# A change to a kernel

A Trainium2 kernel in Tile. Each change is traced through the code before it is run; then its result is given, and at the end why.

## The inputs

From the reference program:

~~~python
D_MODEL = 1024
BATCH = 1
SEQ = 512
DEPTH = 2
CTX_LEN = 256
GRID_W = 64
HEAD_DIM = 64
ROPE_THETA = 10000.0
QBLK = 128
EPS = 1e-6
A_HEADS = (D_MODEL // 2) // HEAD_DIM
A_KV_HEADS = A_HEADS // 4
A_WIDTH = A_HEADS * HEAD_DIM
B_WIDTH = D_MODEL - A_WIDTH
CONV_WIDTH = 31
AB_IN = A_WIDTH + 2 * A_KV_HEADS * HEAD_DIM + 2 * B_WIDTH
C_HEADS = (D_MODEL // 2) // HEAD_DIM
C_KV_HEADS = C_HEADS // 4
C_WIDTH = C_HEADS * HEAD_DIM
WINDOW = 128
D_WIDTH = D_MODEL - C_WIDTH
POOL_SIZES = (2, 4, 8, 16)
POOL_GROUP_WIDTH = D_WIDTH // len(POOL_SIZES)
CD_IN = C_WIDTH + 2 * C_KV_HEADS * HEAD_DIM + D_WIDTH
N_EXPERT_GROUPS = 4
EXPERTS_PER_GROUP = 8
N_EXPERTS = N_EXPERT_GROUPS * EXPERTS_PER_GROUP
TOP_K_INNER = 2
D_EXPERT = D_MODEL // 2
MOE_BLOCK = 128
kernel_name = 'hybrid_dit_gqa_conformer_swa_pool_hmoe'
~~~

The reference program's inputs, by name, type and shape:

~~~text
x: float32 [1, 512, 1024]
c: float32 [1, 1024]
ctx: float32 [1, 256, 1024]
c_ctx: float32 [1024]
mod_w: float32 [2, 1024, 6144]
mod_b: float32 [2, 6144]
ln1_g: float32 [2, 1024]
ln2_g: float32 [2, 1024]
w_in_ab: float32 [1, 1024, 1792]
w_out_ab: float32 [1, 1024, 1024]
q_norm_a: float32 [1, 64]
k_norm_a: float32 [1, 64]
conv_w: float32 [1, 31, 512]
conv_b: float32 [1, 512]
conv_ln_g: float32 [1, 512]
conv_ln_b: float32 [1, 512]
w_in_cd: float32 [1, 1024, 1280]
w_out_cd: float32 [1, 1024, 1024]
q_norm_c: float32 [1, 64]
k_norm_c: float32 [1, 64]
sink_c: float32 [1, 8]
pool_w: float32 [1, 4, 128, 128]
pool_scale: float32 [1, 512]
rt_grp_w: float32 [2, 1024, 4]
rt_grp_b: float32 [2, 4]
rt_exp_w: float32 [2, 1024, 32]
rt_exp_b: float32 [2, 32]
ex_gate: float32 [2, 32, 1024, 512]
ex_up: float32 [2, 32, 1024, 512]
ex_down: float32 [2, 32, 512, 1024]
~~~

## The kernel

This version passes the check below. Parts that the changes do not touch are left out, as marked.

~~~python
from contextlib import ExitStack
import concourse.bass as bass
import concourse.tile as tile
from concourse import mybir
from concourse._compat import with_exitstack
F32 = mybir.dt.float32
F32R = mybir.dt.float32r
BF = mybir.dt.bfloat16
I32 = mybir.dt.int32
AF = mybir.ActivationFunctionType
OP = mybir.AluOpType
AX = mybir.AxisListType
PE = mybir.EngineType.PE
POOL = mybir.EngineType.Pool
COMPUTE = [PE, mybir.EngineType.Activation, mybir.EngineType.DVE, POOL]
SP_ONLY = [mybir.EngineType.SP]
D = 1024
KT = D // 128
NX, NC = 512, 256
XT, CT = NX // 128, NC // 128
NTK = NX + NC
TT = XT + CT
EPS = 1e-6
NE, NG, EPG, FE = 32, 4, 8, 512
POOLS = (2, 4, 8, 16)
TAPS = 31
PTAPS = 11
GAP = TAPS // 2
SEP = GAP + 1
CW = NX + SEP + NC
BIG = 1.0e6
NEG = -1.0e30
BLK = 64
# ... lines 34 to 41 stand in the diff
                    ("cos", XT * 32), ("sin", XT * 32), ("r4", 4), ("r32", 32), ("p", 1), ("half", 1), ("half32k", 1),
                    ("blk", MAXOVF), ("lev", 10), ("icnt", 4 * 32)):
        cols[name] = (off, n)
        off += n
    return cols, off
CONST, NCONST = const_layout()
@with_exitstack
def hybrid_dit_kernel(ctx: ExitStack, tc: tile.TileContext, a, out, dbg=None):
    nc = tc.nc
    dbg = dbg or {}
    def dump(name, ap):
        if name in dbg:
            nc.gpsimd.dma_start(dbg[name], ap)
    keep = ctx.enter_context(tc.tile_pool(name="keep", bufs=1))
    psum = ctx.enter_context(tc.tile_pool(name="psum", bufs=1, space=bass.MemoryType.PSUM))
    dram = ctx.enter_context(tc.tile_pool(name="dram", bufs=1, space=bass.MemoryType.DRAM))
    ctx.enter_context(tc.manual_schedule())
    def pool_of(name, side="left"):
        return tc.tile_pool(name=name, bufs=1, side=side, reuse_waits="tile")
    def sm(name="sm", shape=(128, 512), dt=F32):
        return psum.tile(list(shape), dt, tag="sm", name=name, bufs=4)
    def big(name="big"):
        return psum.tile([128, 1024], F32, tag="big", name=name, bufs=2)
    class Pages:
        def __init__(self):
            self.free, self.held = [], {}
        def add(self, pool, name, n):
            self.free += [(pool, f"{name}{i}") for i in range(n)]
        def drop(self, pool):
            assert not any(p[0] is pool for _, p in self.held.values())
            self.free = [p for p in self.free if p[0] is not pool]
        def new(self, name, dt=F32, shape=(128, PAGE), pools=None):
            i = next(i for i, p in enumerate(self.free) if pools is None or p[0] in pools)
            pool, tag = place = self.free.pop(i)
            t = pool.tile(list(shape), dt, tag=tag, name=name, bufs=1)
            self.held[id(t)] = (t, place)
            return t
        def done(self, tiles):
            for t in tiles:
                self.free.append(self.held.pop(id(t))[1])
    pages = Pages()
    pages.add(keep, "R", 16)
    def load(src, n=4, pools=None, queue=nc.sync):
        w = [pages.new("w", pools=pools) for _ in range(n)]
        for i in range(n):
            queue.dma_start(w[i], src[i])
        return w
    Xs = {}
    def X(t):
        return Xs[t]
    def x_tiles(*ts):
        if 0 in ts:
            xa = keep.tile([128, XT, D], F32, tag="X0", name="X0", bufs=1)
            Xs.update((t, xa[:, t, :]) for t in range(XT))
        for t in range(XT, TT):
            if t in ts:
                Xs[t] = keep.tile([128, D], F32, tag=f"X{t}", name=f"X{t}", bufs=1)
# ... lines 99 to 122 left out
    def xsrc(t):
        return a["x"][t * 128:(t + 1) * 128, :] if t < XT else a["ctx"][(t - XT) * 128:(t - XT + 1) * 128, :]
    def tok(t):
        return slice(t * 128, (t + 1) * 128)
    def gemv(l, ch, w):
        ps = sm("mps")
# ... lines 129 to 133 left out
        pages.done(w)
        rows = keep.tile([128, 512], F32, tag="mrows", name="mrows", bufs=1)
        nc.vector.tensor_copy(rows, ps)
        def finish():
# ... lines 138 to 140 left out
            nc.vector.tensor_tensor(modT[:, l, ch * 4:ch * 4 + 4, :], pt[:, 0:8].rearrange("p (b r) -> p b r", r=2),
                                    mbT[:, l, ch * 4:ch * 4 + 4, None].to_broadcast([128, 4, 2]), OP.add)
        return finish
    def scale_cols(l, which):
        t = keep.tile([128, KT, 2], F32, tag=f"A{which}", name=f"A{which}")
        j = 8 if which == 0 else 32
        nc.vector.scalar_tensor_tensor(t, modT[:, l, j:j + 8, :], 1.0,
                                       lnT[:, which, l, :, None].to_broadcast([128, KT, 2]), OP.add, OP.mult)
        return t
    rowD = [{n: dram.tile([2, D], F32, name=f"row{n}{l}") for n in ("g1", "A2", "B2", "g2")} for l in range(2)]
    def mod_rows(l, name, src):
        ps = sm("gps")
        nc.tensor.transpose(ps[0:16, 0:128], src.rearrange("p k r -> p (k r)"), ident)
        g = keep.tile([16, 128], F32, tag="grow", name="grow", bufs=1)
        nc.vector.tensor_copy(g, ps[0:16, 0:128])
        for r in range(2):
            nc.sync.dma_start(rowD[l][name][r].rearrange("(k n) -> k n", n=128), g[r:r + 15:2, :])
    biasD = [dram.tile([2, 36], F32, name=f"bias{l}") for l in range(2)]
    def router_bias(l):
        ps = sm("bps")
# ... lines 161 to 165 left out
        nc.sync.dma_start(lbias, biasD[l].rearrange("(o r) n -> o r n", o=1).to_broadcast([128, 2, 36]))
    def row_bcast(l, name, r, dst):
        nc.sync.dma_start(dst, rowD[l][name][r:r + 1, :].to_broadcast([128, D]))
# ... lines 169 to 174 left out
    def square_sum(work, src, junk):
        ss = work.tile([128, 1], F32, tag="ss", name="ss", bufs=4)
        nc.scalar.activation(junk, src, AF.Square, accum_out=ss)
        return ss
    def rstd_of(work, src, junk):
        return rpow(work, square_sum(work, src, junk), 1, 1.0 / D)
    class Split:
# ... lines 182 to 187 left out
        def high(self, t):
            hi = pages.new("wh", F32R)
            nc.scalar.activation(hi, t, AF.Copy)
            self.parts[0].append(hi)
        def low(self, t, eng=nc.vector):
            lo = pages.new("wl", F32R)
            eng.tensor_tensor(lo, t, self.parts[0][len(self.parts[1])].bitcast(F32), OP.subtract)
            self.parts[1].append(lo)
            pages.done([t])
# ... lines 197 to 200 left out
        def done(self):
            for p in self.parts:
                pages.done(p)
    rope = {}
    def rope_tables(l, pool):
        for i, nm in ((2 * l, "q"), (2 * l + 1, "k")):
            for fn in ("cos", "sin"):
                t = pool.tile([128, XT, 64], F32, name=f"rope_{nm}_{fn}")
                src = C(fn).rearrange("p (t d) -> p t d", t=XT)
                g = gains[:, i, :]
                if fn == "cos":
                    for h in range(2):
                        nc.gpsimd.tensor_tensor(t[:, :, h * 32:(h + 1) * 32], src,
                                                g[:, None, h * 32:(h + 1) * 32].to_broadcast([128, XT, 32]), OP.mult)
                else:
                    nc.vector.scalar_tensor_tensor(t[:, :, 0:32], src, -1.0,
                                                   g[:, None, 32:64].to_broadcast([128, XT, 32]), OP.mult, OP.mult)
                    nc.gpsimd.tensor_tensor(t[:, :, 32:64], src,
                                            g[:, None, 0:32].to_broadcast([128, XT, 32]), OP.mult)
                rope[nm, fn] = t
    def qk_norm(l, t, ps, withq, v, work, room=None, fill=lambda n: None):
        n0 = 8 if withq else 0
        nh = n0 + 2
        src = ps[:, 512 - 64 * n0:640].rearrange("p (h d) -> p h d", d=64)
        if room is None:
# ... lines 226 to 233 left out
        nc.scalar.activation(t1[:, :nh, :], src, AF.Square)
        nc.scalar.activation(v[:, t, :], ps[:, 640:768], AF.Copy)
        ss = work.tile([128, 10], F32, tag="qss", name="qss", bufs=2)
        nc.vector.tensor_reduce(ss[:, :nh], t1[:, :nh, :], AX.X, OP.add)
        rs = rpow(work, ss[:, :nh], nh, 1.0 / 64)
        fill(2)
        nc.vector.tensor_tensor(qn[:, :nh, :], src, rs[:, :nh, None].to_broadcast([128, nh, 64]), OP.mult)
        return lambda mid=lambda: None: qk_rotate(l, t, n0, qn, W, mid)
    def qk_rotate(l, t, n0, qn, W, mid):
# ... lines 243 to 246 left out
        if t < XT:
            for o, n, nm in parts:
                co, si = rope[nm, "cos"][:, t, :], rope[nm, "sin"][:, t, :]
                nc.gpsimd.tensor_tensor(t1[:, o:o + n, :], qn[:, o:o + n, :], co[:, None, :].to_broadcast([128, n, 64]), OP.mult)
                for d in range(2):
                    nc.vector.tensor_tensor(t2[:, o:o + n, d * 32:d * 32 + 32], qn[:, o:o + n, 32 - d * 32:64 - d * 32],
                                            si[:, None, d * 32:d * 32 + 32].to_broadcast([128, n, 32]), OP.mult)
            mid()
            nc.vector.tensor_tensor(qn[:, :nh, :], t1[:, :nh, :], t2[:, :nh, :], OP.add)
        else:
            for o, n, nm in parts:
                g = gains[:, 2 * l + (0 if nm == "q" else 1), :]
                nc.gpsimd.tensor_tensor(qn[:, o:o + n, :], qn[:, o:o + n, :], g[:, None, :].to_broadcast([128, n, 64]), OP.mult)
            mid()
        kn = qn[:, n0:nh, None, :].to_broadcast([128, 2, 2, 64])
# ... lines 262 to 265 left out
        if withq:
            nc.vector.tensor_tensor(qs[:, :, 1, :].bitcast(F32R), qn[:, 0:8, :], qs[:, :, 0, :], OP.subtract)
        nc.vector.tensor_tensor(ks[:, :, 2:4, :].bitcast(F32R), kn, ks[:, :, 0:2, :], OP.subtract)
        return qs, ks
    def qk_trans(t, parts, QS, KS):
        qs, ks = parts
        pq = []
        if qs is not None:
# ... lines 274 to 282 left out
    class Attention:
        def __init__(self, l, work, units, QS, KS, v, oT, extra, between=lambda i: None):
# ... lines 285 to 320 left out
        def out(self, j, t):
            if t // 2 not in self.oT:
                self.oT[t // 2] = pages.new("oT", shape=(128, 2, 4, 128))
            return self.oT[t // 2][:, t % 2, j, :]
        def scores(self, u):
            l, j, t = self.l, u["j"], u["t"]
            if t >= XT:
                lat, k0 = [], 512
            elif l == 0:
                lat, k0 = list(range(XT)), 0
            else:
                lat = list(range(max(t - 1, 0), min(t + 1, XT - 1) + 1))
                k0 = 512 - 128 * len(lat)
            u["keys"] = lat + list(range(XT, TT))
# ... lines 335 to 337 left out
            masked = [(i, m) for i, m in ((t - 1, 0), (t + 1, 1)) if l == 1 and t < XT and i in lat]
            for h in range(2):
                for dst, src, w in spans:
                    for p in range(2):
                        nc.tensor.matmul(S[h][:, dst:dst + w], self.QS(t)[:, 2 * j + h, :], self.KS[:, 2 * h + p, src:src + w],
# ... lines 343 to 349 left out
        def maxi(self, u, h):
            nm = u["nm"][:, h:h + 1]
            nc.vector.tensor_reduce(nm, u["S"][h][:, u["span"]], AX.X, OP.max, negate=True)
# ... lines 353 to 360 left out
        def norm(self, u, h):
            n, den, rd = 768 - u["span"].start, u["den"][:, h:h + 1], u["rd"][:, h:h + 1]
            if self.l == 1:
                nc.vector.tensor_tensor(den, den, u["es"][:, h:h + 1], OP.add)
            nc.vector.reciprocal(rd, den)
            if h:
                nc.gpsimd.tensor_scalar(u["P"][h][:, :n], u["P"][h][:, :n], rd, 1.0, op0=OP.mult, op1=OP.mult)
            else:
                nc.vector.tensor_scalar(u["P"][h][:, :n], u["P"][h][:, :n], rd, None, op0=OP.mult)
        def trans(self, u):
            nk = len(u["keys"])
            u["tp"] = []
            u["pT"] = self.work.tile([128, 12, 128], F32, tag="pT", name="pT", bufs=2)
            for c0 in range(0, 2 * nk, 4):
                ps = sm("ptp")
                n = min(4, 2 * nk - c0)
                for c in range(c0, c0 + n):
                    nc.tensor.transpose(ps[:, (c - c0) * 128:(c - c0 + 1) * 128],
                                        u["P"][c // nk][:, c % nk * 128:(c % nk + 1) * 128], ident)
                u["tp"].append((ps, c0, n))
        def evac(self, u, g):
            if g < len(u["tp"]):
                ps, c0, n = u["tp"][g]
                dst, src = u["pT"][:, c0:c0 + n, :], ps[:, :n * 128].rearrange("p (c n) -> p c n", n=128)
                nc.scalar.activation(dst, src, AF.Copy)
        def values(self, u):
            nk = len(u["keys"])
            o = u["o"] = sm("o")
            for c, kt in enumerate(u["keys"]):
                for h in range(2):
                    nc.tensor.matmul(o[h * 64:(h + 1) * 64, 0:128], self.v[:, kt, h * 64:(h + 1) * 64], u["pT"][:, h * nk + c, :],
                                     start=(c == 0), stop=(c == nk - 1))
# ... lines 393 to 410 stand in the diff
            for i in range(nt):
                s = tiles[i]
                ps = big("ops")
                self.mm(s, wo, ps, 0, 0, 4)
                if i:
                    self.add(tiles[i - 1], pp, 0)
                if i + 2 < nt:
                    pre_a(tiles[i + 2])
                if i + 1 < nt:
                    self.parts(tiles[i + 1])
                else:
                    self.parts(order[1])
                self.mm(s, wo, ps, 0, 4, KT)
                if i + 2 < nt:
                    pre_b(tiles[i + 2])
                if nt - 1 > i >= nt - 1 - EARLY[l]:
                    wr.steps.pop(0)()
# ... lines 428 to 435 stand in the diff
                s, p = order[i], (order[i - 1] if i else None)
                S[s] = dict(ps=big("ops"))
                self.mm(s, wr, S[s]["ps"], 1, 0, 2)
                if p is not None:
                    self.add(p, S[p]["ps"], 1)
                if i > 1:
                    router.ranks(order[i - 2])
                if i and i + 1 < nt:
                    self.parts(order[i + 1])
                self.mm(s, wr, S[s]["ps"], 1, 2, 3)
                if p is not None:
                    self.chain_b(p, S[p])
                    self.rows_a(p, S[p], nc.gpsimd)
                self.mm(s, wr, S[s]["ps"], 1, 3, 5)
                if i > 1:
                    router.places(order[i - 2])
                if p is not None:
                    self.chain_c(p, S[p])
                    router.select(p)
                    self.rows_b(p, S[p])
                    if p == TT - 1:
                        pages.done(b for (n, r), b in self.b.items() if r)
                        ahead(2)
                self.mm(s, wr, S[s]["ps"], 1, 5, KT)
# ... lines 460 to 477 stand in the diff
            self.f[t] = fh, fl
            o = 0
# ... lines 480 to 486 stand in the diff
            for k in range(k0, k1):
                for c, (x, p) in enumerate(((0, 0), (0, 1), (1, 0))):
                    nc.tensor.matmul(ps[:, h * 512:(h + 1) * 512], f[x][:, k, :], w(p, k, 0, 512),
                                     start=(k == 0 and c == 0), stop=(k == KT - 1 and c == 2))
            if k1 == KT and not (h == 0 and t == self.keep):
# ... lines 492 to 499 stand in the diff
            hT = s["hT"] = self.work.tile([128, KT, 128], F32, tag="h2T", name="h2T", bufs=1)
            ss = self.work.tile([128, 2], F32, tag="ss", name="ss", bufs=4)
            for h in range(2):
                tp = sm("h2p")
                for i in range(4):
                    k = h * 4 + i
                    nc.tensor.transpose(tp[:, i * 128:(i + 1) * 128], X(t)[:, k * 128:(k + 1) * 128], ident)
# ... lines 507 to 513 stand in the diff
                nc.scalar.activation(self.tmp, X(t)[:, h * 512:(h + 1) * 512], AF.Square, accum_out=ss[:, h:h + 1])
            nc.vector.tensor_tensor(ss[:, 0:1], ss[:, 0:1], ss[:, 1:2], OP.add)
            s["rs"] = rpow(self.work, ss[:, 0:1], 1, 1.0 / D)
        def chain_c(self, t, s):
            lg = sm("lg")
            for k in range(KT):
                nc.tensor.matmul(lg[:, 0:36], s["hT"][:, k, :], rw[self.l][:, k, :], start=(k == 0), stop=(k == KT - 1))
            nc.vector.scalar_tensor_tensor(self.router.LG[:, t, :], lg[:, 0:36], s["rs"][:, 0:1],
                                           lbias[:, 0 if t < XT else 1, :], OP.mult, OP.add)
        def rows_a(self, t, s, eng):
            s["x2"] = self.work.tile([128, D], F32, tag="x2", name="x2", bufs=1)
            if self.l == 0:
                eng.tensor_tensor(s["x2"], X(t), self.b["A2", 0 if t < XT else 1], OP.mult)
        def rows_b(self, t, s):
            x2 = s["x2"]
            if self.l == 0:
                nc.vector.scalar_tensor_tensor(x2, x2, s["rs"][:, 0:1], self.b["B2", 0 if t < XT else 1], OP.mult, OP.add)
            else:
                nc.scalar.activation(x2, X(t), AF.Copy, scale=s["rs"][:, 0:1])
            nc.sync.dma_start(hD[self.l][tok(t), :], x2)
    def modulate_T(l, r, h, ps, dst):
        for i in range(4):
            k = h * 4 + i
            src = ps[:, i * 128:(i + 1) * 128]
            g, b = A2s[l][:, k, r:r + 1], modT[:, l, 24 + k, r:r + 1]
            if i % 2:
                nc.vector.tensor_scalar(dst[:, k, :], src, g, b, op0=OP.mult, op1=OP.add)
            else:
                nc.scalar.activation(dst[:, k, :], src, AF.Identity, bias=b, scale=g)
    def proj(ps, h, tk, w, o, n, ks=range(KT)):
        for k in ks:
            for c, (x, p) in enumerate(((0, 0), (0, 1), (1, 0))):
                nc.tensor.matmul(ps[:, o:o + n], h(x, k, tk), w(p, k, 0, n), start=(k == 0 and c == 0),
# ... lines 547 to 559 left out
    def small_params():
        nc.sync.dma_start(convp, a["conv_p"].rearrange("p (c n) -> p c n", c=4))
        nc.sync.dma_start(gains, a["qk_g"].rearrange("(o l) n -> o l n", o=1).to_broadcast([128, 4, 64]))
        nc.sync.dma_start(rbias, a["rt_b"].rearrange("(o l) n -> o l n", o=1).to_broadcast([2, 2, 36]))
        router(0)
        nc.sync.dma_start(sinks, a["sink"].to_broadcast([128, 8]))
# ... lines 566 to 572 left out
    def col0(t):
        return t * 128 if t < XT else NX + SEP + (t - XT) * 128
# ... lines 575 to 595 left out
            self.v += [first] + [lambda i=i: tap(i) for i in range(1, TAPS - PTAPS)]
            self.p += [lambda i=i: ptap(i) for i in range(TAPS - PTAPS, TAPS)]
        def merge(self, ct):
            while ct not in self.started:
                self.fill(1)
            nc.vector.tensor_tensor(self.acc[:, ct, :], self.acc[:, ct, :], self.part[ct], OP.add)
        def fill(self, nv, np=0):
            for _ in range(min(nv, len(self.v))):
                self.v.pop(0)()
            for _ in range(min(np, len(self.p))):
                self.p.pop(0)()
        def finish(self):
            self.fill(len(self.v), len(self.p))
            for ct in (2, 3):
                self.merge(ct)
    def products_done(feats, then):
        pages.done(feats)
        then()
    def mixer_ab(more, after_products):
        with pool_of("m0") as m0:
            pages.add(m0, "M", 4)
            acc = m0.tile([128, 4 * CW], F32, name="acc")
            xn = [pages.new("xn") for _ in range(3)] + [acc[:, i * D:(i + 1) * D] for i in range(3)]
            acc = acc.rearrange("p (c n) -> p c n", c=4)
            oT = {}
            tiles = [4, 5, 3, 0, 1, 2]
            ln = {}
            def ln_a(t, work, tag, bufs):
                ps = sm("lnp")
                for ct in range(4):
                    nc.tensor.transpose(ps[:, ct * 128:(ct + 1) * 128], acc[:, ct, col0(t):col0(t) + 128], ident)
                st = work.tile([128, 6], F32, tag="bst", name="bst", bufs=2)
                nc.vector.bn_stats(st, ps)
# ... lines 629 to 635 stand in the diff
                for ct in range(4):
                    nc.tensor.transpose(pb[:, ct * 128:(ct + 1) * 128], ln[t][:, ct * 128:(ct + 1) * 128], ident)
                for ct in range(4):
                    nc.scalar.activation(acc[:, ct, col0(t):col0(t) + 128], pb[:, ct * 128:(ct + 1) * 128], AF.Silu,
                                         bias=convp[:, ct, TAPS + 2:TAPS + 3], scale=convp[:, ct, TAPS + 1:TAPS + 2])
            with pool_of("m0r", "right") as mr, pool_of("m0h") as mh:
                hi = mh.tile([128, KT, NTK], F32R, name="hi")
                v = mr.tile([128, TT, 128], F32, name="v")
                glu = mr.tile([128, 4, CW + 2 * GAP], F32, name="glu")
                conv = Conv(mr, glu, acc)
                with pool_of("m0a") as work:
                    last_q, KS = mixer_ab_in(work, xn, hi, v, glu, conv)
                with pool_of("m0b") as work:
                    def last(i):
                        if i < 2:
                            ln_a(tiles[i], mr, "prod", 2)
                        if i > 0:
                            ln_b(tiles[i - 1])
                    wo = mixer_ab_att(work, lambda t: hi[:, :, tok(t)], KS, v, oT, conv, last_q, last)
            slot = more()
# ... lines 656 to 662 stand in the diff
            dump(f"X0{t}", X(t))
        return slot
    def mixer_ab_in(work, xn, hi, v, glu, conv):
        la = keep.tile([128, 5, NTK], F32R, tag="X0", name="la", bufs=1)
        lows = [la[:, k, :] for k in range(5)]
        lows += [keep.tile([128, NTK], F32R, tag=f"X{t}", name=f"l{t}", bufs=1) for t in range(XT, TT)]
        def h(x, k, tk):
            return lows[k][:, tk] if x else hi[:, k, tk]
        for t in range(TT):
            nc.sync.dma_start(xn[t], xsrc(t))
            if t == 1:
                nc.sync.dma_start(cst, a["const"])
        mod = {ch: load(a["mod_w"][0, ch]) for ch in (0, 2)}
        w0 = Split(load(a["w_in_ab"][0]), 512)
        mod[1] = load(a["mod_w"][0, 1])
        for t in range(TT):
            rs = rstd_of(work, xn[t], big("junk"))
            nc.vector.tensor_scalar(xn[t], xn[t], rs[:, 0:1], None, op0=OP.mult)
        for a0, a1 in ((0, GAP), (GAP + NX, GAP + NX + SEP), (GAP + CW, CW + 2 * GAP)):
            nc.gpsimd.memset(glu[:, :, a0:a1], 0.0)
        f0 = gemv(0, 0, mod[0])
        mod[3] = load(a["mod_w"][0, 3])
        f0()
        f1 = gemv(0, 2, mod[2])
        f1()
        A = keep.tile([128, KT, 2], F32, tag="A0", name="A0")
        def scales(k0):
            nc.vector.scalar_tensor_tensor(A[:, k0:k0 + 4], modT[:, 0, 8 + k0:12 + k0, :], 1.0,
                                           lnT[:, 0, 0, k0:k0 + 4, None].to_broadcast([128, 4, 2]), OP.add, OP.mult)
        scales(0)
        tps = {}
        def trans(k):
            p = tps[k] = [sm("tp0"), sm("tp1")]
            for t in range(TT):
                nc.tensor.transpose(p[t // 4][:, t % 4 * 128:(t % 4 + 1) * 128], xn[t][:, k * 128:(k + 1) * 128], ident)
        def conv_k(k):
            p = tps[k]
            hf = work.tile([128, NTK], F32, tag="W", name="hf", bufs=2)
            if k == 7:
                pages.done(xn[0:3])
                lows.append(pages.new("l7", F32R, (128, NTK)))
# ... lines 704 to 706 left out
            eng = nc.gpsimd if k % 2 else nc.vector
            eng.tensor_tensor(lows[k], hf, hi[:, k, :].bitcast(F32), OP.subtract)
# ... lines 709 to 715 left out
        def gate(ps):
            sig = work.tile([128, NTK], F32, tag="qn", name="sig", bufs=2)
            nc.scalar.activation(sig, ps[:, 0:NTK], AF.Sigmoid)
            return sig
# ... lines 720 to 749 left out
        sig = gate(pg)
        glu_of(0, pu, sig)
        small_tables(tri)
        for ct in range(1, 4):
# ... lines 754 to 760 left out
            if ct == 2:
                w0.done()
# ... lines 763 to 765 left out
            sig = gate(ps)
# ... lines 767 to 777 left out
        w1.done()
# ... lines 779 to 783 left out
        for i in range(TT):
# ... lines 785 to 796 left out
            if i == TT - 1:
                wq.done()
                wkv.done()
                pages.done(lows[7:])
# ... lines 801 to 803 left out
            room = rooms[i] = [pages.new("room") for _ in range(3)] if i > 3 else None
# ... lines 805 to 814 left out
        def last(i):
            qk_trans(seq[i], Q[i], lambda t: hi[:, :, tok(t)], la)
            pages.done(rooms[i])
        return [lambda i=i: last(i) for i in (4, 5)], la
    mods = []
    def mixer_ab_att(work, QS, KS, v, oT, conv, last_q, last):
# ... lines 821 to 824 left out
        wo = Split(raw, 512)
        st, fin = [], []
        units = [(j, t) for t in (4, 5, 0, 1, 2, 3) for j in range(4)]
        def rows():
            A2s[0] = scale_cols(0, 1)
            mod_rows(0, "g1", modT[:, 0, 16:24, :])
            mod_rows(0, "A2", A2s[0])
            mod_rows(0, "B2", modT[:, 0, 24:32, :])
            router_bias(0)
        def extra(i):
# ... lines 835 to 851 left out
            if st:
                t = st.pop(0)
                wo.high(t)
                low.append(lambda: wo.low(t))
# ... lines 856 to 872 left out
        for t in st:
            wo.step(t)
        return wo
    wt = keep.tile([128, TT, 2], F32, name="wt")
# ... lines 877 to 882 left out
    class Router:
# ... lines 884 to 895 left out
        def select(self, t):
# ... lines 897 to 899 left out
            nc.vector.tensor_reduce(gm, gl, AX.X, OP.max)
            nc.vector.scalar_tensor_tensor(sc, gl, gm, C("r4"), OP.is_ge, OP.mult)
            nc.vector.tensor_reduce(g2, sc, AX.X, OP.max)
            nc.vector.tensor_scalar(pen, sc, g2, NEG, op0=OP.is_lt, op1=OP.mult)
            nc.vector.tensor_tensor(em.rearrange("p (g e) -> p g e", g=NG), el, pen[:, :, None].to_broadcast([128, NG, EPG]), OP.add)
            for k in range(2):
                m, sc2, b, o = self.m[:, k, t:t + 1], T(NE, "sc2"), T(1, "b"), self.O[:, 2 * t + k, :]
                nc.vector.tensor_reduce(m, em, AX.X, OP.max)
                nc.vector.scalar_tensor_tensor(sc2, em, m, C("r32"), OP.is_equal, OP.mult)
                nc.vector.tensor_reduce(b, sc2, AX.X, OP.max)
# ... lines 910 to 918 left out
        def ranks(self, t):
# ... lines 920 to 922 left out
            if self.begun:
                nc.tensor.matmul(pr, onesb, self.sums[:, None, :].to_broadcast([128, 2, NE]), start=False, stop=False)
# ... lines 925 to 928 left out
            nc.vector.tensor_reduce(rank, rk, AX.X, OP.add)
# ... lines 930 to 949 left out
        def finish(self):
# ... lines 951 to 953 left out
            for q in range(2):
                src = tk[q * 64:(q + 1) * 64].rearrange("p b (g q i) -> p b g q i", g=2, q=2)[:, :, :, q, :]
                nc.vector.tensor_scalar(gidx[q * 64:(q + 1) * 64].rearrange("p b (g i) -> p b g i", g=2), src,
# ... lines 957 to 965 left out
        def weights(self, work):
            nt, gl = self.nt, self.LG[:, :, 0:4]
            T = lambda shape, name: work.tile([128] + shape, F32, name=name)
            gm, gd, gs, d, ex = T([nt], "wgm"), T([nt, 4], "wgd"), T([nt], "wgs"), T([nt], "wd"), T([nt], "wex")
            nc.vector.tensor_reduce(gm, gl, AX.X, OP.max)
            nc.vector.tensor_tensor(gd, gl, gm[:, :, None].to_broadcast([128, nt, 4]), OP.subtract)
            nc.vector.tensor_tensor(d, self.m[:, 1, :], self.m[:, 0, :], OP.subtract)
            nc.scalar.activation(gd, gd, AF.Exp)
            nc.scalar.activation(ex, d, AF.Exp)
            nc.vector.tensor_reduce(gs, gd, AX.X, OP.add)
# ... lines 976 to 978 left out
        def slots(self, pool, work):
# ... lines 980 to 990 left out
            nc.vector.tensor_tensor(ow, self.O, wt[:, :nt, :].rearrange("p t k -> p (t k)")[:, :, None].to_broadcast([128, 2 * nt, NE]),
# ... lines 992 to 1006 left out
    def moe(run, tail):
        l, nt = run.l, run.nt
        with pool_of(f"moe{l}") as pool:
            pages.add(pool, "S", NS[l])
# ... lines 1011 to 1020 left out
    TAIL = NE - 3
    class Experts:
# ... lines 1023 to 1033 left out
        def ahead(self, most=None, spare=0, queue=nc.sync):
            while self.queue and most != 0 and len(pages.free) > spare and any(p[0] in self.pools for p in pages.free):
                n, i, p = self.queue.pop(0)
                t = pages.new("w", pools=self.pools)
# ... lines 1038 to 1040 left out
        def used(self, *chunks):
            for c in chunks:
                pages.done(self.W.pop(c))
            self.ahead()
        def buffers(self, pool):
# ... lines 1046 to 1048 left out
            self.Xg = [[pool.tile([128, D], F32, name=f"Xg{b}{i}") for i in range(n)] for b, n in ((0, 3), (1, 1))]
            for t in self.Xg[0] + self.Xg[1]:
                nc.scalar.activation(t, zeros.to_broadcast([128, D]), AF.Copy)
            for ps in (self.gu, self.yy):
                nc.scalar.activation(ps.rearrange("p b n -> p (b n)"), zeros.to_broadcast([128, D]), AF.Copy)
# ... lines 1054 to 1071 left out
        def add(self, t, c, ps):
            x = X(t)[:, c * 512:(c + 1) * 512]
            nc.vector.tensor_tensor(x, x, ps, OP.add)
        def result(self, n, yy):
            e, rows = order[n], slice(n % 2 * 64, (n % 2 + 1) * 64)
            ys = self.wp.tile([128, D], F32, tag="ys", name="ys", bufs=1)
# ... lines 1078 to 1080 left out
        def parts(self, n, ys):
            if n == NE - 2:
                self.hl[n // 2] = [pages.new(nm, F32R) for nm in ("hi", "lo")]
            elif n % 2 == 0:
                self.hl[n // 2] = [self.wp.tile([128, D], F32R, tag=nm, name=nm, bufs=1) for nm in ("hi", "lo")]
            hi, lo = self.hl[n // 2]
            rows, eng = slice(n % 2 * 64, (n % 2 + 1) * 64), nc.vector if n >= TAIL else nc.gpsimd
            for c in (slice(0, 512), slice(512, D)) if n >= TAIL else (slice(0, D),):
                nc.scalar.activation(hi[rows, c], ys[rows, c], AF.Copy)
                eng.tensor_tensor(lo[rows, c], ys[rows, c], hi[rows, c].bitcast(F32), OP.subtract)
# ... lines 1091 to 1097 left out
        def combine(self, m, oh, then=None):
            for c in range(2):
                for t in range(self.nt):
# ... lines 1101 to 1103 left out
                    if then and t % 3 == 1:
                        x, y = X(t)[:, c * 512:(c + 1) * 512], self.wp.tile([128, D], F32, tag="ys", name="ys", bufs=1)[:, 0:512]
# ... lines 1106 to 1111 left out
        def block(self, b, w, tk):
            hi, lo = (self.wp.tile([128, 512], F32R, tag=nm, name=nm, bufs=1) for nm in ("bhi", "blo"))
            ys = self.wp.tile([128, D], F32, tag="ys", name="ys", bufs=1)[:, 0:512]
# ... lines 1115 to 1118 left out
            nc.gpsimd.tensor_tensor(lo, ys, hi.bitcast(F32), OP.subtract)
# ... lines 1120 to 1126 left out
        def transposed(self, src, b, n):
            xt = self.wp.tile([128, KT, 128], F32, tag=f"xt{b}", name=f"xt{b}", bufs=n)
            for h in range(2):
                ps = sm("xtp")
                for k in range(4):
                    nc.tensor.transpose(ps[:, k * 128:(k + 1) * 128], src[:, (h * 4 + k) * 128:(h * 4 + k + 1) * 128], ident)
# ... lines 1133 to 1153 left out
        def hidden_T(self, n, hh, nb):
# ... lines 1155 to 1158 left out
            if self.l == 1 and n > TAIL:
                t = pages.new("ht")[:, 0:512].rearrange("p (b c g n) -> p b c g n", b=2, c=2, g=2)
# ... lines 1161 to 1169 left out
        def main(self):
# ... lines 1171 to 1261 left out
            def store(t, c):
                c = slice(c * 512, (c + 1) * 512)
                nc.sync.dma_start(out[t * 128:(t + 1) * 128, c], X(t)[:, c])
            self.combine(NP - 1, oh.pop(NP - 1), store)
        def gates(self):
            while len(self.g2b) < 1 + (self.nt > XT) and any(p[0] is keep for p in pages.free):
                t = pages.new("g2b", pools=[keep])
                row_bcast(self.l, "g2", len(self.g2b), t)
                self.g2b.append(t)
        def overflow(self, rp, cnt):
            nlev = (self.ntok - 2 * BLK) // BLK
            over = rp.tile([128, NE, nlev], F32, name="over")
            nc.vector.tensor_tensor(over, cnt[:, :, None].to_broadcast([128, NE, nlev]),
                                    C("lev")[:, None, :nlev].to_broadcast([128, NE, nlev]), OP.is_gt)
            self.nblk = rp.tile([128, NE], F32, name="nblk")
            nc.vector.tensor_reduce(self.nblk, over, AX.X, OP.add)
            tot = rp.tile([128, 1], F32, name="tot")
            nc.vector.tensor_reduce(tot, self.nblk, AX.X, OP.add)
# ... lines 1280 to 1288 left out
        def rest(self, rp, toti, O, rank, nt):
            l, ns, nblk, Xr = self.l, 2 * nt, self.nblk, self.Xg[0][0]
            W = [pages.new("w") for _ in range(12)]
            nrest = nc.values_load(toti[0:1, 0:1], min_val=0, max_val=MAXOVF,
                                   skip_runtime_bounds_check_because="24 blocks of 64 hold all the assignments")
            with tc.If(nrest > 0):
# ... lines 1295 to 1303 left out
                nc.vector.tensor_tensor(exc, inc, nblk, OP.subtract)
                spare = dict(tag="ys0", bufs=3) if l == 0 else dict(tag="ys", bufs=1)
                cmp = rp.tile([128, MAXOVF, NE], BF, name="cmp", **spare)
                nc.vector.tensor_tensor(cmp, inc[:, None, :].to_broadcast([128, MAXOVF, NE]),
                                        C("blk")[:, :, None].to_broadcast([128, MAXOVF, NE]), OP.is_le)
                bexp = rp.tile([128, MAXOVF], F32, name="bexp")
                nc.vector.tensor_reduce(bexp, cmp, AX.X, OP.add)
# ... lines 1311 to 1314 left out
                nc.vector.tensor_tensor(ob, O, exc[:, None, :].to_broadcast([128, ns, NE]), OP.mult)
                slot = rp.tile([128, ns], F32, name="slot")
                nc.vector.tensor_reduce(slot, ob, AX.X, OP.add)
# ... lines 1318 to 1364 left out
            pages.done(W)
        def rest_store(self, rp, ri):
            ys = rp.tile([128, 512], F32, tag="ys1", name="ysr", bufs=1)
            nc.scalar.activation(ys, self.yy[:, 0, :], AF.Copy)
            nc.gpsimd.indirect_dma_start(out=yD[self.l][:4 * self.ntok, :],
                                         out_offset=bass.IndirectOffsetOnAxis(ap=ri[:, 0:1], axis=0),
                                         in_=ys[:, :], in_offset=None, bounds_check=4 * self.ntok - 1,
                                         oob_is_err=False)
    def combine_load(l, t):
        y = [pages.new("y") for _ in range(2)]
        src = yD[l][t * 512:(t + 1) * 512, :].rearrange("(p k q) n -> p k (q n)", k=2, q=2)
        for k in range(2):
            nc.sync.dma_start(y[k], src[:, k, :])
        return y
    def combine(t, y, g2b, eng=nc.vector):
        nc.scalar.activation(y[0], y[0], AF.Copy, scale=wt[:, t, 0:1])
        nc.vector.scalar_tensor_tensor(y[0], y[1], wt[:, t, 1:2], y[0], OP.mult, OP.add)
        eng.tensor_tensor(y[0], y[0], g2b[0 if t < XT else 1], OP.mult)
        nc.vector.tensor_tensor(X(t), X(t), y[0], OP.add)
    PAD = 8
    def mixer_cd(g2b, more, after_products):
        with pool_of("m1") as m1:
            Qs = {}
            def QS(t):
                if t not in Qs:
                    Qs[t] = pages.new("QS1", F32R, (128, 8, 128), [keep, m1])
                return Qs[t]
            v = m1.tile([128, TT, 128], F32, name="v1")
            pages.add(m1, "M", 7)
            oT, uT = {}, []
            with pool_of("m1k") as mk:
                KS = mk.tile([128, 4, NTK], F32R, name="KS1")
                us = mk.tile([128, 4, NX + 2 * PAD], F32, name="us")
                with pool_of("m1a") as work:
# ... lines 1399 to 1404 stand in the diff
            with pool_of("m1c") as work:
                def feat(t):
                    return [oT[t // 2][:, t % 2]] + [u[:, :, tok(t)] for u in uT]
                OutProj(1, work, list(range(XT)), wo, feat, lambda t: None, lambda t: None,
                        lambda: products_done(list(oT.values()) + uT, after_products), slot.router(work),
                        lambda n: slot.ahead(spare=n))
            pages.drop(m1)
        return slot
    def mixer_cd_in(m1, mk, g2b, QS, KS, v, us):
        seq = [0, 4, 1, 5, 2, 3]
        Y, P, Q, U = {}, {}, {}, {}
        A = scale_cols(1, 0)
        wkv = Split(first.pop(), 256)
        nc.gpsimd.memset(us[:, :, 0:PAD], 0.0)
        nc.gpsimd.memset(us[:, :, PAD + NX:], 0.0)
        rope_tables(1, mk)
        def rows(t, eng=nc.vector, then=lambda: None):
            y = Y[t]
            combine(t, y, g2b, eng)
            then()
            ss = square_sum(mk, X(t), y[1])
            def normed():
                rs = rpow(mk, ss, 1, 1.0 / D)
                nc.vector.tensor_scalar(y[0], X(t), rs[:, 0:1], None, op0=OP.mult)
                if t >= XT:
                    pages.free.append((keep, f"X{t}"))
                if t in (TT - 1, XT - 1):
                    pages.done([g2b[t // XT]])
            return normed
        def trans(t):
            y, r = Y[t], 0 if t < XT else 1
            hf = y[1].rearrange("p (k n) -> p k n", k=KT)
# ... lines 1437 to 1443 left out
            hi = pages.new("hi", F32R, (128, KT, 128))
            pages.done(y[0:1])
            lo = pages.new("lo", F32R, (128, KT, 128))
            for g in range(2):
                for i in range(4):
                    k = 4 * g + i
                    src, a1, b1 = pss[g][:, i * 128:(i + 1) * 128], A[:, k, r:r + 1], modT[:, 1, k, r:r + 1]
                    if i == 3:
                        nc.vector.tensor_scalar(hf[:, k, :], src, a1, b1, op0=OP.mult, op1=OP.add)
                    else:
                        nc.scalar.activation(hf[:, k, :], src, AF.Identity, bias=b1, scale=a1)
                ks = slice(4 * g, 4 * g + 4)
                nc.vector.tensor_copy(hi[:, ks, :], hf[:, ks, :])
                nc.vector.tensor_tensor(lo[:, ks, :], hf[:, ks, :], hi[:, ks, :].bitcast(F32), OP.subtract)
            pages.done(y[1:2])
# ... lines 1459 to 1475 left out
        def qkv(t, i):
            if i == 0:
                proj(P[t], h(t), None, wkv, 512, 256)
            if t < XT:
# ... lines 1480 to 1493 left out
        for i, t in enumerate(seq):
# ... lines 1495 to 1500 left out
            if i + 1 < TT:
# ... lines 1502 to 1504 left out
            if t < XT:
                pu = sm("pu")
                proj(pu, h(t), None, wu, 0, 512)
            pages.done(Y.pop(t))
            if i + 3 < TT:
                Y[seq[i + 3]] = combine_load(0, seq[i + 3])
            nxt = []
            def fill(n):
                if i + 2 < TT:
                    nxt.append(rows(seq[i + 2], nc.vector))
            Q[t] = qk_norm(1, t, P[t], t < XT, v, mk, fill=fill)
            if i > 0 and seq[i - 1] < XT:
                u_trans(seq[i - 1])
            if i + 1 < TT:
# ... lines 1519 to 1521 left out
            if t < XT:
                U[t] = mk.tile([128, 512], F32, tag="ut", name="ut", bufs=2)
                nc.scalar.activation(U[t], pu, AF.Copy)
        for w in (wkv, wq, wu):
            w.done()
# ... lines 1527 to 1533 left out
    def pool_sum(work, g, us, w):
# ... lines 1535 to 1544 left out
        def centre():
            q = work.tile([128, NX], F32, tag="q", name="q", bufs=2)
            nc.vector.scalar_tensor_tensor(q[:, 16:NX - 16], r[:, 16:NX - 16], 1.0 / w, u[:, 16:NX - 16], OP.mult, OP.subtract)
            for o, i0 in ((0, 0), (NX - 16, 16)):
                nc.vector.tensor_tensor(q[:, o:o + 16], r[:, o:o + 16], ic[:, i0:i0 + 16], OP.mult)
                nc.vector.tensor_tensor(q[:, o:o + 16], q[:, o:o + 16], u[:, o:o + 16], OP.subtract)
            return q
        return centre
    def mixer_cd_att(work, QS, KS, v, us, oT, uT, last):
# ... lines 1554 to 1558 left out
        wo = Split(raw, 512)
        st, fin, later = [], [], []
        def rows():
            A2s[1] = scale_cols(1, 1)
            mod_rows(1, "g1", modT[:, 1, 16:24, :])
            router_bias(1)
        def extra(i):
# ... lines 1566 to 1574 left out
            if i % 4 == 3:
                pages.done([QS(i // 4)])
# ... lines 1577 to 1588 left out
            if st:
                t = st.pop(0)
                wo.high(t)
                low.append(lambda: wo.low(t))
        def pool(g):
            mean = pool_sum(work, g, us, POOLS[g])
            def mix(q):
                py = sm("py")
                nc.tensor.matmul(py, pw[:, g, :], q, start=True, stop=True)
                if g % 2 == 0:
                    uT.append(pages.new("uT", shape=(128, 2, NX)))
# ... lines 1600 to 1610 left out
        units = [(j, t) for t in range(XT) for j in range(4)]
# ... lines 1612 to 1614 left out
        for t in st:
            wo.step(t)
        return wo
    right = [ExitStack(), ExitStack()]
    def extra_slot(l):
        gp = right[0].enter_context(pool_of(f"route{l}", "right"))
        p = right[1].enter_context(pool_of(f"x4{l}", "right"))
        pages.add(p, "T", NT[l])
        nt = TT if l == 0 else XT
# ... lines 1624 to 1633 left out
    def close_slot():
        for t in list(pages.held.values()):
            if t[1][0] is runs[-1].pools[1]:
                pages.done([t[0]])
# ... lines 1638 to 1646 left out
def constants():
# ... lines 1648 to 1661 left out
    for name, fn in (("cos", np.cos), ("sin", np.sin)):
        put(name, fn(ang).astype(f).reshape(XT, 128, 32).transpose(1, 0, 2).reshape(128, -1))
# ... lines 1664 to 1679 left out
def layouts(i):
    import numpy as np
    i = {k: np.asarray(v) for k, v in i.items()}
    def rows(w, n=D):
        s = w.shape
        return np.swapaxes(w.reshape(*s[:-2], s[-2] // 128, 128, s[-1]), -3, -2)
    def paged(w):
        s = w.shape[:w.ndim - 2]
# ... lines 1688 to 1702 left out
    def pairs(w):
        return w.reshape(-1, 2, 4, w.shape[1] // 8).swapaxes(1, 2).reshape(w.shape)
    q, kv, u, g = pairs(wa[:, :512]), wa[:, 512:768], wa[:, 768:1280], wa[:, 1280:]
    ug = np.stack([u.reshape(D, 4, 128), g.reshape(D, 4, 128)], 2).reshape(D, 2, 512)
# ... lines 1707 to 1716 left out
    wo = np.stack([i["w_out_ab"][0], i["w_out_cd"][0]])
    att = wo[:, :512].reshape(2, 2, 4, 64, D).transpose(0, 2, 1, 3, 4).reshape(2, 512, D)
    wo = rows(np.concatenate([att, wo[:, 512:]], 1))
    o["w_out"] = paged(wo.reshape(2, 128, KT, 2, 512).transpose(0, 3, 1, 2, 4))
# ... lines 1721 to 1738 left out
    return {k: np.ascontiguousarray(v) for k, v in o.items()}
def kernel(**inputs):
# ... lines 1741 to 1747 left out
    for name, v in layouts(inputs).items():
        arrays[f"in_{name}_dram"] = v
        args[name] = nc.dram_tensor(f"in_{name}_dram", v.shape, _mybir.dt.from_np(v.dtype), kind="ExternalInput").ap()
    out = nc.dram_tensor("out_0_dram", (NX, D), _mybir.dt.float32, kind="ExternalOutput").ap()
# ... lines 1752 to 1754 left out
    return r.results[0]["out_0_dram"].reshape(1, NX, D)
~~~

## The check

Each version is built for the chip and then run in the instruction-level simulator with its race detector on. The run must end, and the outputs must be finite and agree with the reference within bounds. A version can fail by a data race, a semaphore race, a deadlock, NaN or inf, wrong values, a read of memory that it has not written, or a refusal by the build. The simulator fills memory that was never written with NaN and refuses most reads of bytes that still belong to an earlier tile. Tile gives a tile its slot at its first write; tiles of one tag take their slots in the order in which the code first writes them, while other ready work may be reordered; a deadlock over slots is found when the kernel is built. The race detector takes semaphore waits and drains, with what follows from them, as order. Queue order serves between TensorE's matmuls and transposes, except in the row-tile case below; on another engine it does not order a compute instruction's write after an earlier compute instruction's read, whatever the distance. It also counts as data races, when nothing orders them, two engines on one PSUM bank and 32-partition quadrant, reads included; two matmuls from different row tiles of one tiling mode into one bank and quadrant; and two Pool instructions in which different Q7 cores both read or both write the same 16 partitions, the cores being counted from each operand's start partition. A wait on an engine's compute instruction covers its earlier compute instructions. Most reads of SBUF or PSUM bytes last written under another tensor's name are refused, padding included.

## Change 1, to the kernel above

~~~diff
--- before.py
+++ after.py
@@ -34,8 +34,8 @@
 MAXOVF = 24
 PAGE = 1024
 FIRST = (7, 3)
-NT = (9, 11)
-NS = (5, 0)
+NT = (12, 11)
+NS = (2, 0)
 def const_layout():
     cols, off = {}, 0
     for name, n in (("id", 128), ("s2", 2), ("iota", 256),
@@ -393,18 +393,16 @@
     hD = [dram.tile([NTK, D], F32, name=f"hD{l}") for l in range(2)]
     yD = [dram.tile([NTK * 4, 512], F32, name=f"yD{l}") for l in range(2)]
     A2s = [None, None]
-    SPARE, EARLY = ((6, 4), (1, 1)), (2, 2)
+    SPARE, EARLY = ((8, 4), (1, 1)), (2, 2)
     class OutProj:
         def __init__(self, l, work, tiles, wo, feat, pre_a, pre_b, after_products, router, ahead):
             self.l, self.work, self.feat, self.router = l, work, feat, router
             nt = len(tiles)
+            self.f, self.keep = {}, tiles[-1]
+            self.gate(0)
             raw = load(a["w_out"][l, 1])
-            self.f, self.b, self.keep = {}, {}, tiles[-1]
-            for r in range(1 - l, -1, -1):
-                for name in ("g1", "A2", "B2")[:3 - 2 * l]:
-                    b = self.b[name, r] = pages.new(name) if r else work.tile([128, D], F32, name=f"{name}b")
-                    row_bcast(l, name, r, b)
             ahead(SPARE[0][l])
+            self.eng = nc.vector
             self.parts(tiles[0])
             wr = Split(raw, 512)
             order = tiles[-1:] + tiles[:-1]
@@ -428,8 +426,16 @@
                 pp = ps
             wo.done()
             self.add(tiles[-1], pp, 0)
+            pages.done([self.g1])
+            self.gate(1)
             for f in wr.steps:
                 f()
+            self.b = {}
+            for r in range(1, -1, -1):
+                for name in ("A2", "B2") * (l == 0):
+                    self.b[name, r] = pages.new(name)
+                    row_bcast(l, name, r, self.b[name, r])
+            self.eng = nc.gpsimd
             ahead(SPARE[1][l])
             S = {}
             for i in range(nt):
@@ -460,18 +466,26 @@
                 if i == nt - 1:
                     wr.done()
                     after_products()
+            self.eng = nc.vector
             q, p = order[-2:]
             self.add(p, S[p]["ps"], 1)
+            pages.done([self.g1])
             router.ranks(q)
             self.chain_b(p, S[p])
             router.places(q)
             self.rows_a(p, S[p], nc.vector)
             self.rows_b(p, S[p])
+            pages.done(b for (n, r), b in self.b.items() if r == 0)
             self.chain_c(p, S[p])
             router.select(p)
             router.ranks(p)
             router.places(p)
             router.finish()
+        def gate(self, h):
+            g = self.g1 = pages.new("g1", shape=(128, 2, 512))
+            for r in range(2 - self.l):
+                src = rowD[self.l]["g1"][r:r + 1, h * 512:(h + 1) * 512]
+                nc.sync.dma_start(g[:, r, :], src.to_broadcast([128, 512]))
         def parts(self, t):
             fh = self.work.tile([128, KT, 128], F32R, tag="fh", name="fh", bufs=2)
             fl = pages.new("fl", F32R, (128, KT, 128))
@@ -480,7 +494,7 @@
             for src in self.feat(t):
                 n = src.shape[1]
                 nc.scalar.activation(fh[:, o:o + n, :], src, AF.Copy)
-                nc.vector.tensor_tensor(fl[:, o:o + n, :], src, fh[:, o:o + n, :].bitcast(F32), OP.subtract)
+                self.eng.tensor_tensor(fl[:, o:o + n, :], src, fh[:, o:o + n, :].bitcast(F32), OP.subtract)
                 o += n
         def mm(self, t, w, ps, h, k0, k1):
             f = self.f[t]
@@ -492,8 +506,8 @@
                 pages.done([f[1]])
         def add(self, t, ps, h):
             c, r = slice(h * 512, (h + 1) * 512), 0 if t < XT else 1
-            tmp = self.tmp = self.work.tile([128, 512], F32, tag="otmp", name="otmp", bufs=2)
-            nc.vector.tensor_tensor(tmp, ps[:, c], self.b["g1", r][:, c], OP.mult)
+            tmp = self.tmp = self.work.tile([128, 512], F32, tag="otmp", name="otmp", bufs=1)
+            nc.vector.tensor_tensor(tmp, ps[:, c], self.g1[:, r, :], OP.mult)
             nc.vector.tensor_tensor(X(t)[:, c], X(t)[:, c], tmp, OP.add)
         def chain_b(self, t, s):
             r = 0 if t < XT else 1
@@ -507,7 +521,7 @@
                 for i in range(4):
                     k = h * 4 + i
                     src, g = tp[:, i * 128:(i + 1) * 128], A2s[self.l][:, k, r:r + 1]
-                    if h:
+                    if h and self.eng is nc.vector:
                         nc.vector.tensor_scalar(hT[:, k, :], src, g, None, op0=OP.mult)
                     else:
                         nc.scalar.activation(hT[:, k, :], src, AF.Copy, scale=g)
@@ -629,7 +643,7 @@
                 mv = work.tile([128, 2], F32, tag="bmv", name="bmv", bufs=2)
                 nc.vector.bn_aggr(mv, st)
                 rs = rpow(work, mv[:, 1:2], 1, 1.0)
-                yn = ln[t] = work.tile([128, 512], F32, tag=tag, name="yn", bufs=bufs)
+                yn = ln[t] = work.tile([128, 512 if bufs > 1 else D], F32, tag=tag, name="yn", bufs=bufs)[:, 0:512]
                 nc.vector.tensor_scalar(yn, ps, mv[:, 0:1], rs[:, 0:1], op0=OP.subtract, op1=OP.mult)
             def ln_b(t):
                 pb = sm("lnb")
@@ -656,7 +670,7 @@
             with pool_of("m0c") as work:
                 def feat(t):
                     return oT[t // 2][:, t % 2], acc[:, :, col0(t):col0(t) + 128]
-                OutProj(0, work, tiles, wo, feat, lambda t: ln_a(t, work, "yn", 1), ln_b,
+                OutProj(0, work, tiles, wo, feat, lambda t: ln_a(t, work, "x2", 1), ln_b,
                         lambda: products_done(oT.values(), after_products), slot.router(work), lambda n: slot.ahead(spare=n))
             pages.drop(m0)
         for t in range(TT):
@@ -1399,6 +1413,7 @@
                     pages.add(work, "E", 9)
                     last = mixer_cd_in(m1, mk, g2b, QS, KS, v, us)
                     pages.drop(work)
+                pages.free += [(keep, f"X{t}") for t in range(XT, TT)]
                 with pool_of("m1b") as work:
                     wo = mixer_cd_att(work, QS, KS, v, us, oT, uT, last)
             slot = more()
~~~

### Trace

1. The hunks, in order.
   - Constants: `NT` goes from (9, 11) to (12, 11) and `NS` from (5, 0) to (2, 0). These count 4 KiB pages in the "T" and "S" pools.
   - `SPARE` for layer 0 goes from 6 to 8. In `OutProj.__init__`, `g1` becomes a half-width page from `gate(0)`, and the loads of `A2` and `B2` leave this place.
   - Between the two loops, `g1` is released, `gate(1)` is taken, and `A2`/`B2` are loaded into four pages for layer 0. `self.eng` becomes gpsimd.
   - At the tail, `self.eng` returns to vector, with releases of `g1` and of the `r == 0` rows. `gate` itself is new.
   - `parts` subtracts on `self.eng`. `add` uses tag `otmp` with one buffer and reads `self.g1[:, r, :]`.
   - `chain_b` chooses vector or scalar by `self.eng`.
   - `ln_a` makes a tile of D columns when `bufs` is 1, and layer 0 passes it tag "x2".
   - `mixer_cd`: after `mixer_cd_in`, `pages.free += [(keep, f"X{t}") for t in range(XT, TT)]`, which touches tags X4 and X5 of `keep`.

2. Space on layer 0. The T pool gains 3 pages (12 KiB) and S loses 3 (12 KiB), so these balance in the MoE phase. In `m0c`, the work tiles `g1b`, `A2b` and `B2b` (3 x 4096 B), one `otmp` (2048 B) and `yn` (2048 B) go, 16384 B in all, against 12288 B gained by T. The sum falls by 4096 B, so this closes.

3. Gate contents. `src` is 512 columns of one `rowD` row, broadcast to 128 partitions, written to `g[:, r, :]`. For l=0, r runs over 0 and 1; for l=1 only over 0. `add` on l=1 has t < XT, hence r=0. Every byte read is written. `rowD["g1"]` is written in the attention phase through `mod_rows`, earlier in program order, and Tile tracks it. The tile is (128, 2, 512) F32, 4096 B per partition, the size of a page. Closed.

4. Is `g1` of half 0 released before a reader? `self.add(tiles[-1], pp, 0)` stands before `pages.done([self.g1])`, and every `add(..., 1)` comes after `gate(1)`. The last `add(p, ..., 1)` precedes the second release. The halves match. Closed.

5. `A2`/`B2`: loaded for r=1, then r=0. For l=0, `rows_a` first reads them for p=order[0], inside the second loop. The r=1 pair is released at `p == TT - 1`. `tiles = [4, 5, 3, 0, 1, 2]` gives order 2, 4, 5, 3, 0, 1, so by p=5 both context tiles are done. The r=0 pair is released after the last `rows_b`. For l=1 the dictionary is empty and both release expressions are empty; `rows_a` and `rows_b` do not read it there. Closed.

6. `otmp` with one buffer: `chain_b(p)` writes `self.tmp` as Square output after `add(p)` and before the next `add` makes a new tile. Its last access stands earlier in program order than the next first write. No cycle comes from that.

7. Tag "x2" shared by `ln_a` and `rows_a`, one buffer: in trip i, `pre_a(tiles[i + 2])` writes `yn` and `pre_b(tiles[i + 2])` reads it in the same trip. `rows_a` first runs in the second loop. The lifetimes are sequential, both tiles are D wide, and only 512 columns of `yn` are written and read. Closed.

8. Pool engine operands: `fl`, `src` and `fh` in `parts` lie in SBUF, so the Trainium skill's PSUM page (GpSimd cannot touch PSUM) is met. In `chain_b` the PSUM source goes to scalar or vector. Closed.

9. The last hunk: who else puts X4 and X5 on the free list? In `mixer_cd_in`, `normed` has `if t >= XT: pages.free.append((keep, f"X{t}"))`. The diff does not touch that line. `seq = [0, 4, 1, 5, 2, 3]` runs t=4 and t=5 once each, so after `mixer_cd_in` both places are already in circulation. The hunk appends each a second time. `pages.drop(work)` removes only places whose pool is `work`, and so leaves the `keep` entries.

10. Does `Pages` close that? `new` pops the first match, and calls `pool.tile(..., tag=tag, bufs=1)`; `held` is keyed by `id(t)`. Nothing tests for a place already held. Tag X4 can therefore be handed to two live tiles, while it has one slot.

11. Are both copies held at the same time? For layer 1 the real places are R 16, X4, X5 and M 7, so 25; the list now counts 27. `pop(i)` takes the front and `done` appends to the back, so places circulate in turn. In `mixer_cd_att` and `OutProj` long holders pile up: `wo` with 4 high and 4 low pages, `oT` 2, `uT` 2, then `g1` 1, `raw` 4 becoming `wr` 8, and `fl` of one or two tiles. `slot.ahead(spare=n)` then takes what is free beyond 4, then 1, in its pools. That is about 21 pages at once (`wo` is released before most of `wr` is made) besides prefetched weights, out of 25 real ones, so both copies of a tag come to be held together. The exact pair depends on left-out lines (`extra`, `self.pools`).

12. What follows. The second tile of tag X4 gets its slot only when the first is released, which is after the first's last access. If the two are, say, a `wo` part and another page used by the same products (`fl`, `uT`), the first's last readers are matmuls in `OutProj` that stand later in TensorE's order than, or need, the second's write. The writer of the second waits for those matmuls, and they wait for the second. With `manual_schedule` the order of each engine is the code's, so nothing reorders out of it. This is a slot cycle, found when the kernel is built.

13. Weighing. Steps 2 to 8 close. Step 9 is certain from printed lines; step 12 depends on which holders get the duplicates, but long-lived pages in layer 1 fill nearly the whole list. The slot mechanism makes the late writer wait, so neither a silent overwrite nor a stale read is the likely first sign. The forecast is a deadlock over the X4/X5 slots, at the build.

Verdict before the run: it deadlocks (chance of passing: 6 in 100).

### Result

The version deadlocked.

~~~text
DeadlockException: Deadlock detected!
Tile w_9535 (needed by I-9539, InstDMACopy from kernel.py::87) is waiting for a slot of tag 'X4' of pool 'keep' (bufs=1); all of that tag's slots are held by QS1_9318.
If the tiles on a line above must be live at the same time, raise bufs= for their tag or give some of them another tag.
  line 1767, in kernel: with _tile.TileContext(nc) as tc:
~~~

## Trying a fix

Step 9 found the fault: `normed` already frees X4 and X5, and the last hunk appends both again. The message's w_9535, needed by I-9539, got place X4 while QS1_9318 held its only slot. Removing the second append suffices; `normed`'s earlier one serves `mixer_cd_in`.

~~~diff
--- before.py
+++ after.py
@@ -1414,5 +1414,4 @@
                     last = mixer_cd_in(m1, mk, g2b, QS, KS, v, us)
                     pages.drop(work)
-                pages.free += [(keep, f"X{t}") for t in range(XT, TT)]
                 with pool_of("m1b") as work:
                     wo = mixer_cd_att(work, QS, KS, v, us, oT, uT, last)
~~~

Each X4 and X5 place is again listed once, so the list of layer 1 counts its 25 real pages, and the attention draws on the same places as in the passing kernel. `g1` now costs one page there, but about 17 are held after the `raw` load, and `ahead` leaves 4 for `fl` and two early splits. The risks are that this count falls short in left-out lines, or that the deadlock hid a race in the Pool subtractions or the shared "x2" tag. Chance of passing: 77 in 100.

The patched version passed the check.

The run confirms that listing X4 and X5 once ends the deadlock, and no race or wrong value showed behind it; the patched version was not run on a chip. The patch cures the fault and gives up only the added line. The forecast's 25 pages leave out the 11 T places that likely join before `OutProj`, through `more` and left-out lines. No other hunk was tested alone.

## Why change 1 failed

A tag's `bufs` slots bound its live tiles, as the message and the check's text say, and `Pages` asks for `bufs=1`; so a (pool, tag) pair may stand in the free list only once. Before the change nothing tested this: the lines were safe because `normed` alone returned the two context places, once each, and `new` took a place off the list until `done` put it back.

On a chip. The build stops while the instructions are being ordered, so no program exists and nothing reaches a chip.

The trace in hindsight. The forecast was right, and steps 9 and 10 decided it.

Step 11 rested partly on left-out lines, as it said, and guessed late holders: "`wo` with 4 high and 4 low pages", `g1`, `fl`. Its list omits the QS pages altogether, though `QS` takes them from `[keep, m1]`, and a QS page was the holder. Its "25 real ones" is also short for `OutProj`: `slot = more()` stands before it, and `extra_slot`, which is likely what `more` calls, adds `NT[1]`, 11 places, to the same list by `pages.add(p, "T", NT[l])`.

Step 12 offered its pair with "say", with `OutProj` matmuls as last readers; the holder's page is released in `mixer_cd_att`. The mechanism, a second tile waiting for the single slot, stands. The patched version, which differs in that one line, passed.

To carry over. When a change adds entries to a hand-kept free list of single-slot tags, search for every other line that returns the same tag. Where the list does not itself refuse a place already listed or held, each place must be returned only once for each time it is taken.
